# A change to a kernel

A Trainium2 kernel in raw Bass. Each change is traced through the code before it is run; then its result is given, and at the end why.

## The inputs

From the reference program:

~~~python
D_MODEL = 1024
BATCH = 1
SEQ = 512
DEPTH = 2
HEAD_DIM = 64
ATTN_W = D_MODEL // 2
N_Q_HEADS = ATTN_W // HEAD_DIM
N_KV_HEADS = N_Q_HEADS // 4
GQA_GROUP = N_Q_HEADS // N_KV_HEADS
KV_W = N_KV_HEADS * HEAD_DIM
CONV_W = D_MODEL // 4
CONV_HEADS = CONV_W // HEAD_DIM
CONV_K = 3
FFT_W = D_MODEL // 4
FFT_GROUP_DIM = 64
FFT_GROUPS = FFT_W // FFT_GROUP_DIM
MIX_W = ATTN_W + CONV_W + FFT_W
IN_SIZES = (ATTN_W, KV_W, KV_W, ATTN_W, CONV_W, CONV_W, CONV_W, CONV_W, FFT_W, FFT_W)
IN_W = sum(IN_SIZES)
GRID_W = 64
ROPE_THETA = 10000.0
ROPE_HALF = HEAD_DIM // 2
Q_BLOCK = 128
RMS_EPS = 1e-6
LN_EPS = 1e-5
DEEPNORM_ALPHA = (2 * DEPTH) ** 0.25
DEEPNORM_BETA = (8 * DEPTH) ** -0.25
ADA_SCALE = 0.1
N_EVEN = (DEPTH + 1) // 2
N_ODD = DEPTH // 2
D_FF = 2816
FFN_RES = 0.5
NORM_EPS = 1e-6
CHUNK = 64
CONV_W_2 = 4
GLA_HEADS = 4
GLA_DK = 64
GLA_DV = 128
GLA_LORA = 16
GLA_GATE_NORM = 16.0
GLA_QK = GLA_HEADS * GLA_DK
GLA_V = GLA_HEADS * GLA_DV
GDN_HEADS = 4
GDN_DK = 128
def setup_inputs(seed=0):
    out = dict(first_inputs(seed))
    for name, value in second_inputs(seed + 1).items():
        if name != "x":
            out[name + "_2"] = value
    return out
def setup_inputs(seed=0):
    import zlib
    import numpy as np
    out = dict(_drawn_inputs(seed))
    spreads = {}
    factors = {'b_ada': 4.133,
     'q_gain': 8.0,
     'k_gain': 8.0,
     'rwkv_a0_2': 3.509,
     'rwkv_k_k_2': 12.143,
     'rwkv_ln_w_2': 2.96,
     'rwkv_ln_b_2': 6.693,
     'lru_ba_2': 64.0,
     'lru_bx_2': 45.066,
     'lru_conv_b_2': 3.206}
    for name, (base, spread) in spreads.items():
        noise = np.random.default_rng([zlib.crc32(name.encode()), seed]).standard_normal(out[name].shape)
        drawn = base * np.exp(spread * noise) if base else spread * noise
        out[name] = __import__('jax').numpy.asarray(drawn.astype(out[name].dtype))
    for name, factor in factors.items():
        out[name] = (out[name] * factor).astype(out[name].dtype)
    return out
~~~

## The kernel

This version passes the check below. Parts that the changes do not touch are left out, as marked.

~~~python
from contextlib import ExitStack
import numpy as np
import concourse.bass as bass
from concourse import mybir
F32 = mybir.dt.float32
F32R = mybir.dt.float32r
ALU = mybir.AluOpType
ACT = mybir.ActivationFunctionType
AX_X = mybir.AxisListType.X
P = 128
D = 1024
T = 512
# ... lines 13 to 16 left out
CH = 64
# ... lines 18 to 26 left out
LEVELS = 6
# ... lines 28 to 77 left out
CSTS = [("ident", P), ("onesD", P), ("cos", T), ("sin", T), ("reset", T), ("incl", P), ("strict", P),
        *[(f"{m}c", CH) for m in ("ident", "incl", "strict", *[f"lev{b}" for b in range(LEVELS)])], ("hidec", CH), ("ones128", P), ("ones1", P),
# ... lines 80 to 93 left out
    def signal(step=None):
# ... lines 95 to 104 left out
def write_program(nc, known, x_in, w_k, w_d0, w_d1, w_shift, w_ada, c_in, vec_in, cst_in, small_in, dft_in, out):
    with ExitStack() as ctx:
# ... lines 107 to 122 left out
        GATE = sb("silu_gate", [P, 4, T])
# ... lines 124 to 128 left out
        STATE = sb("state", [P, 4 * P])
        NORM = sb("norm_columns", [P, 12])
        PS = [ctx.enter_context(nc.psum_tensor(f"bank{i}", [P, T], F32)) for i in range(8)]
# ... lines 132 to 148 left out
        pe_signal, pe_so_far, pe_done = step_counter("pe", sem("pe_steps"), known, seen)
        act_signal, act_so_far, act_done = step_counter("act", sem("act_steps"), known, seen)
        dve_signal, dve_so_far, dve_done = step_counter("dve", sem("dve_steps"), known, seen)
        def v(name, j=0):
            return VEC[:, VCOL[name] + j:VCOL[name] + j + 1]
        def cst(name, a=0, b=None):
            c, n = CCOL[name]
            return CST[:, c + a:c + (n if b is None else b)]
# ... lines 157 to 168 left out
        def col(tt, w=P):
# ... lines 170 to 205 left out
        for q, half in enumerate(HALVES):
            FFN_GROUPS += [("pair", q, p, w) for p in range(half) for w in range(2)]
# ... lines 208 to 231 left out
        LOWER, SCORE, STATE_KEPT = [tile(28), tile(29)], [tile(30), tile(31)], tile(27)
        DXS, DXT = [tile(25), tile(26)], [cst("cos"), cst("sin")]
        DNT, DNXS = [tile(9), tile(10)], [cst("sel"), STATE[:]]
# ... lines 235 to 247 left out
        KEYED = [tile(i) for i in (32, 33, 34, 35)]
        Z = [tile(40), tile(41), cst("sin"), cst("sel")]
        XS, XT = [tile(12), tile(22)], [tile(23), cst("cos")]
        NT, NXS = [GATE[:, 0, :], GATE[:, 1, :]], [GATE[:, 2, :], GATE[:, 3, :]]
# ... lines 252 to 254 left out
        def by_head(ap):
            return ap.rearrange("p (h c) -> p h c", c=CH)
        def mask_heads(name):
            return cst(name + "c").unsqueeze(1).broadcast_to([P, 8, CH])
# ... lines 259 to 330 left out
        def _(pe):
            def mm(o, lhsT, rhs, start=True, stop=True):
                return pe.matmul(o, lhsT, rhs, start=start, stop=stop, skip_group_check=True)
            def step(ins, *name):
                ins.then_inc(*pe_signal(name if len(name) > 1 else name[0]))
# ... lines 336 to 405 left out
            def spread(norm):
                pe.wait_ge(*dve_done("rstd", norm))
                for tt in range(TT):
                    ins = mm(PS[7][:, col(tt)], RSTD[:, 0, 4 + tt:5 + tt].broadcast_to([P, P]), cst("ident"))
# ... lines 410 to 415 left out
            def layer_norm(norm):
# ... lines 417 to 426 left out
                elif norm[0] == "ln":
# ... lines 428 to 439 left out
                    for tt in range(TT):
                        ins = mm(PS[6][:, col(tt)], NORM[:, 8 + tt:9 + tt].broadcast_to([P, P]), cst("ident"))
# ... lines 442 to 456 left out
            def token_major(name, t0, n, bank):
                for t in range(n):
                    pe.wait_ge(tile_copied, COPIED[name] + t0 + t + 1)
                    for tt in range(TT):
                        ins = pe.transpose(PS[bank + t][:, col(tt)], tile(t0 + t)[:, col(tt)], cst("ident"))
                    step(ins, "turn", name, t)
            def first_block(l):
# ... lines 464 to 503 left out
                def scores(p):
# ... lines 505 to 515 left out
                    step(ins, "score", l, p)
                def turn(p, s):
# ... lines 518 to 522 left out
                    for st in range(TT):
                        ins = pe.transpose(PS[4 + s][:, col(st)], probs(p, s)[:, col(st)], cst("ident"))
# ... lines 525 to 615 left out
            def ffn(f):
# ... lines 617 to 626 left out
                for q, half in enumerate(HALVES):
# ... lines 628 to 632 left out
                    for j in range(first, 2 * half):
# ... lines 634 to 640 left out
                    u0, n = UNIT0[f"down{f}{q}"], half // 2
                    for t in range(KT):
                        bank_free("down", q, t)
                        for part in range(2):
# ... lines 645 to 647 left out
                            for k in range(n):
# ... lines 649 to 651 left out
                                ins = product(o, wh[:, col(k)], wl[:, col(k)], HID[:, x, :], HID[:, 12 + x, :],
                                              x == 0, x == half - 1)
                            ins.then_inc(unit_used, 1)
                post_rms(f)
            def even_mixer():
# ... lines 657 to 675 left out
                def decay_inputs():
                    pe.wait_ge(*act_done("gate", 1))
                    pick = cst("ident", DA_ROW, DA_ROW + 64).rearrange("p (w x) -> p w x", w=2)[:, :, 0:4]
# ... lines 679 to 690 left out
                def turn_values(h):
# ... lines 692 to 694 left out
                    for tt in range(TT):
                        ins = pe.transpose(PS[5 + h % 2][:, col(tt)], tile(GV + h)[:, col(tt)], cst("ident"))
                    step(ins, "vtok", h)
                def turn_gla_keys():
                    for j in range(2):
                        pe.wait_ge(*dve_done("kdec", j))
                        for tt in range(TT):
                            ins = pe.transpose(PS[3 + j][:, col(tt)], tile(27 + j)[:, col(tt)], cst("ident"))
# ... lines 703 to 744 left out
                def turn_keys(h):
# ... lines 746 to 754 left out
                    for tt in range(TT):
                        ins = pe.transpose(bank[:, col(tt)], tile(DK + h)[:, col(tt)], cst("ident"))
# ... lines 757 to 765 left out
                def decay_rows(g):
# ... lines 767 to 769 left out
                    step(mm(PS[3 + g].rearrange("p (h c) -> p h c", c=CH), cst("ident"),
# ... lines 771 to 777 left out
                def spread_head(c, h):
                    for tt in range(TT):
                        ins = mm(PS[7][:, col(tt)], small(c)[:, 4 * tt + h:4 * tt + h + 1].broadcast_to([P, P]), cst("ident"))
# ... lines 781 to 801 left out
                                         tile(DK + h)[:, col(c, CH)], BIG[:, DK + h:DK + h + 5:4, col(c, CH)])
                        step(ins, "dkq", tt)
                def each_block():
                    for x in range(2):
# ... lines 806 to 830 stand in the diff
                        pe.wait_ge(*dve_done("dqk", h - 1))
                    else:
                        pe.wait_ge(*dve_done("glascaled", 2))
                    spread_head(C_EGC, h)
                def turn_delta_values(h):
                    pe.wait_ge(*(act_done("dvtok", h - 1) if h else dve_done("dqk", 3)))
                    pe.wait_ge(*act_done("dsilu", 8 + h))
                    for tt in range(TT):
                        ins = pe.transpose(PS[7][:, col(tt)], tile(DV + h)[:, col(tt)], cst("ident"))
# ... lines 840 to 849 left out
                        mm(PS[6][:, h * P + r:h * P + r + CH], STATE[:, col(h)], tile(DQ + h)[:, col(c, CH)],
                           start=(h == 0 and r == 0), stop=False)
                def solved(c):
                    tt, r = c // 2, slice(CH * (c % 2), CH * (c % 2) + CH)
# ... lines 854 to 861 stand in the diff
                    step(ins, "dx", c)
                def to_state(c):
                    tt, r = c // 2, slice(CH * (c % 2), CH * (c % 2) + CH)
                    pe.wait_ge(*act_done("dv", c))
# ... lines 866 to 873 left out
                def delta_squares(tt):
# ... lines 875 to 877 left out
                    for h in range(4):
                        at = 4 * tt + h
                        ins = mm(PS[3 if tt == 3 else 7][:, at:at + 1], DXS[tt % 2][:, col(h)], cst("ones128", 0, 1))
                    step(ins, "dms", tt)
                def delta_scale(tt):
# ... lines 883 to 885 left out
                    for h in range(4):
                        at = 4 * tt + h
                        ins = mm(ROW_BANK[tt][:, col(h)], small(C_RSTD)[:, at:at + 1].broadcast_to([P, P]), cst("ident"))
                    step(ins, "drows", tt)
                leading_units(u0, [dense_bank(name, j)[:] for j in range(LEAD)], name)
                for j in range(LEAD, U_SOLVE):
# ... lines 892 to 938 left out
                    elif j == 21:
                        gla_scale(2)
                    if j not in (15, 19):
                        part(j, 6 if j == 10 else 5 if j == 18 else 4, KT)
# ... lines 943 to 950 stand in the diff
                    nx(0, level)
                    nx(1, level)
                    if level % 2:
                        part(u, 4, 6)
# ... lines 955 to 1069 left out
            def rwkv():
# ... lines 1071 to 1082 left out
                def tokens(tt):
                    for q in TOKEN_ORDER[tt > 0]:
# ... lines 1085 to 1089 left out
                        for j in range(4):
                            ins = pe.transpose(PS[4 + q][:, col(j)], tile(base + j)[:, col(tt)], cst("ident"))
                        step(ins, "rtok", tt, q)
                def each_matrix():
                    for j in range(4):
                        for s in range(2):
                            for r in (0, CH):
                                yield j, s, r, hc(2 * j + s)
                def key_values(tt):
                    pe.wait_ge(*act_done("rtok", tt, 0))
                    pe.wait_ge(*dve_done("raak", tt))
# ... lines 1101 to 1132 stand in the diff
                    step(ins, "rw", tt)
                    if tt < 2:
                        pe.wait_ge(*act_done("rtok", 3, g))
                    else:
                        pe.wait_ge(*dve_done("ruc", 3))
                    for j, s, r, h in each_matrix():
                        ins = mm(PS[4 + g][r:r + CH, h], XT[g][r:r + CH, h], Z[tt][r:r + CH, h])
                    step(ins, "ru", tt)
# ... lines 1141 to 1146 left out
                    return ins
                def from_state(c):
                    if c == 0:
                        return
                    tt, r = c // 2, CH * (c % 2)
                    pe.wait_ge(*act_done("rw", tt))
                    pe.wait_ge(*dve_done("rstate", c - 1))
                    if c == 4:
                        pe.wait_ge(*act_done("ru", 3))
                    for j in range(4):
                        for s in range(2):
                            f = slice(CH * s, CH * s + CH)
                            ins = mm(PS[4 + s][r:r + CH, col(j, CH)], tile(24 + j)[f, col(c, CH)], STATE[f, col(j, CH)])
                    step(ins, "rws", c)
                    pe.wait_ge(*pe_done("ryc", c - 1))
# ... lines 1162 to 1168 left out
                def to_state(c):
                    tt, r = c // 2, CH * (c % 2)
                    pe.wait_ge(*(dve_done("ruc", c) if c else act_done("ru", 0)))
# ... lines 1172 to 1228 left out
                for tt in range(1, TT):
                    matrices(tt)
                    key_values(tt - 1)
                    tokens(tt)
# ... lines 1233 to 1240 stand in the diff
                        nx(a, level)
                        nx(b, level)
                        if together:
                            from_state(c)
# ... lines 1245 to 1302 left out
        def _(act):
            def a(o, i, func, *name, bias=0.0, scale=1.0, chain=True, accum=None):
                extra = {} if accum is None else {"accum_out": accum}
                ins = nc.scalar.activation(o, i, func, bias=bias, scale=scale, **extra)
                ins.then_inc(*act_signal((name if len(name) > 1 else name[0]) if name else None))
                if chain:
                    act.wait_ge(*act_so_far())
# ... lines 1310 to 1313 left out
            def kept_rstd(norm):
                act.wait_ge(*pe_done("spread", norm))
                a(RSTD[:, 1, :], PS[7][:], ACT.Copy, "rstd", norm, chain=False)
# ... lines 1317 to 1325 left out
            def shifted_squares(k, l):
                act.wait_ge(*dve_done("xs", ("pln", l), k))
# ... lines 1328 to 1337 left out
            def following_norm(l):
# ... lines 1339 to 1344 left out
                a(NORM[:, 8:12], PS[0][:, 0:T:P], ACT.Copy, "mean", norm, chain=False)
                a(NORM[:, 0:4], PS[0][:, 0:T:P], ACT.Square, "off", norm, chain=False)
                variance_root(norm)
            def high(u):
# ... lines 1349 to 1354 left out
                nc.scalar.activation(WH[:, u % SPLIT, 0:w], RING[:, u % SLOTS, 0:w], ACT.Copy).then_inc(unit_high, 1)
            def split_tiles(name, source, after=None):
                for k in range(KT):
                    act.wait_ge(*(after or dve_done("t", name, k)))
                    a(H[:, k, :], source(k), ACT.Copy, "t", name, k, chain=False)
            def project(name, dest=None, scale=None):
                u0, c0 = UNIT0[name], COPIED[name]
                for j in range(COUNT[name]):
                    if dest is not None:
# ... lines 1364 to 1368 left out
                        nc.scalar.activation(tile(dest + j), dense_bank(name, j)[:], ACT.Copy,
                                             scale=1.0 if scale is None else scale(j)).then_inc(tile_copied, 1)
                    high(u0 + j + SPLIT)
                    if name.startswith("firstout"):
                        l = int(name[8])
                        if j == 4:
                            act.wait_ge(*pe_done("mean4", ("pln", l)))
                            a(tile(18), PS[6][:], ACT.Copy, "mean4", ("pln", l), scale=2.0, chain=False)
# ... lines 1377 to 1393 left out
            def pre_norm(name, w, after):
                for k in range(KT):
                    act.wait_ge(*after(k))
                    a(H[:, k, :], X[:, k, :], ACT.Copy, "t", name, k, scale=v("nw", w * 8 + k), chain=False)
                    a(tile(k), X[:, k, :], ACT.Square, "sq", name, k, chain=False)
            def turned(name, t0, n, bank):
                for t in range(n):
                    act.wait_ge(*pe_done("turn", name, t))
                    a(tile(t0 + t), PS[bank + t][:], ACT.Copy, "turn", name, t, chain=False)
            def first_block(l):
# ... lines 1404 to 1413 left out
                for j in range(K0, FILLING):
                    evict(j, ACT.Copy)
# ... lines 1416 to 1421 left out
                def turned_probs(p, s):
# ... lines 1423 to 1425 left out
                    a(BIG[:, 24 + 4 * s:28 + 4 * s, col(p % 4)], by_tt(PS[4 + s][:]), ACT.Copy, "pT", l, p, s, chain=False)
                def ft(tt):
                    act.wait_ge(*pe_done("ft", l, tt))
                    a(tile(TURNED_BY_FT[tt]), PS[6 + tt][:], ACT.Copy, "ft", l, tt, chain=False)
                def high_of_output(k):
                    act.wait_ge(*(dve_done("yattn", l, k) if k < 4 else dve_done("conv", l, k - 4) if k < 6 else
                                  dve_done("four", l, k - 6)))
                    a(H[:, k, :], tile(Y_FIRST[k]), ACT.Copy, "t", f"firstout{l}", k, chain=False)
                for p in range(PAIRS + 1):
                    if p % 2 == 0 and 2 <= p <= 12:
                        if p == 2:
                            act.wait_ge(*dve_done("rope", l, 4))
                        evict(FILLING + p // 2 - 1, ACT.Copy)
                    if p == 12:
                        act.wait_ge(*dve_done("conv", l, 1))
                        act.wait_ge(*pe_done("fmix", l))
                        a(GATE[:, 2, :], PS[6][:], ACT.Copy, "fmix", l, chain=False)
# ... lines 1443 to 1462 left out
            def ffn(f):
                for q, half in enumerate(HALVES):
# ... lines 1465 to 1469 left out
                    for p in range(half):
# ... lines 1471 to 1478 left out
                        a(HID[:, p, :], GATE[:, 2 + p % 2, :], ACT.Copy, "hidden", f, q, p, chain=False)
                    if q == 1:
                        root_table()
                    for t in range(KT):
# ... lines 1483 to 1485 left out
                        if q == 0:
                            act.wait_ge(unit_used, down + 2 * t + 2)
                            a(tile(24 + t), ffn_bank("down", 0, t)[:], ACT.Copy, "downed", f, 0, t, chain=False)
# ... lines 1489 to 1493 left out
            def even_mixer():
# ... lines 1495 to 1522 left out
                def turned_values(h):
                    act.wait_ge(*pe_done("vtok", h))
                    a(tile(GV + h), PS[5 + h % 2][:], ACT.Copy, "vtok", h, chain=False)
                def turned_gla_keys():
                    for j in range(2):
                        act.wait_ge(*pe_done("kdT", j))
                        a(tile(25 + j), PS[3 + j][:], ACT.Copy, "kdT", j, chain=False)
                def first_tap(j):
# ... lines 1531 to 1534 left out
                    a(tile(y), tile(EVEN_TILE[j]), ACT.Copy, "tap", t, scale=v("gdnconv", 36 + t), chain=False)
# ... lines 1536 to 1541 left out
                def turned_keys(h):
# ... lines 1543 to 1546 left out
                    for tt in range(TT):
                        a(GATE[:, h, col(tt)], bank[:, col(tt)], ACT.Copy, *(("kdec", h) if tt == TT - 1 else ()),
                          scale=small(C_KDEC)[:, 4 * tt + h:4 * tt + h + 1], chain=False)
                def gla_output(h):
                    act.wait_ge(*pe_done("o", "gla", h))
# ... lines 1552 to 1559 stand in the diff
                        a(tile(DV + h)[:, col(tt)], PS[7][:, col(tt)], ACT.Copy, *(("dvtok", h) if tt == TT - 1 else ()),
                          scale=small(C_KLEN)[:, 4 * tt + h:4 * tt + h + 1], chain=False)
                def silu_of(j):
                    act.wait_ge(tile_copied, c0 + j + 1)
                    a(tile(EVEN_TILE[j]), tile(EVEN_TILE[j]), ACT.Silu, "silu", j, chain=False)
                def solved(c):
                    tt, r = c // 2, slice(CH * (c % 2), CH * (c % 2) + CH)
                    act.wait_ge(*pe_done("dx", c))
                    a(BIG[r, DV:DV + 4, col(tt)], by_tt(PS[4][r, :]), ACT.Copy, "dv", c, chain=False)
                def output(tt):
# ... lines 1570 to 1572 left out
                    a(DXS[tt % 2], PS[6][:], ACT.Square, chain=False)
                    a(BIG[:, DQ:DQ + 4, col(tt)], by_tt(PS[6][:]), ACT.Copy, "dsq", tt, chain=False)
# ... lines 1575 to 1612 left out
                    if j == 18:
                        for g in range(2):
                            act.wait_ge(*dve_done("fade0", g))
                            a(FADE[g], FADE[g], ACT.Exp, "fade", g, chain=False)
# ... lines 1617 to 1628 stand in the diff
                        high(u0 + j + SPLIT)
                        if level == 5:
                            turned_delta_values(3)
                        silu_of(j)
# ... lines 1633 to 1646 left out
                def split(k):
                    act.wait_ge(*(dve_done("y", k) if k < 4 else dve_done("dscaled", 3)))
                    a(H[:, k, :], tile(Y_MIX[0][k]), ACT.Copy, "t", "mixout0", k, chain=False)
# ... lines 1650 to 1660 left out
            def odd_projection():
# ... lines 1662 to 1688 left out
                for j in range(N_ODD):
# ... lines 1690 to 1704 left out
                    else:
# ... lines 1706 to 1709 left out
                        a(tile(SHIFTED[j]), raw(j), ACT.Copy, "kept", j, scale=KEPT[:, SHIFTED[j]:SHIFTED[j] + 1],
# ... lines 1711 to 1754 left out
            def rwkv():
                for tt in range(TT):
                    if tt:
# ... lines 1758 to 1760 left out
                        a(Z[tt - 1], PS[4][:], ACT.Copy, "rz", tt - 1, chain=False)
                    else:
                        act.wait_ge(*dve_done("bonus", 3))
                    for q in TOKEN_ORDER[tt > 0]:
                        base = TOKENS[q][1]
                        act.wait_ge(*pe_done("rtok", tt, q))
                        a(BIG[:, base:base + 4, col(tt)], by_tt(PS[4 + q][:]), ACT.Copy, "rtok", tt, q, chain=False)
# ... lines 1768 to 1770 left out
                act.wait_ge(*pe_done("rz", 3))
                a(Z[3], PS[4][:], ACT.Copy, "rz", 3, chain=False)
                def output(tt):
                    act.wait_ge(*pe_done("ryc", 2 * tt + 1))
                    a(BIG[:, 0:4, col(tt)], by_tt(PS[7][:]), ACT.Copy, "ry", tt, chain=False)
# ... lines 1776 to 1783 stand in the diff
                        act.wait_ge(*pe_done("rw", tt))
                        for odd in range(2):
                            a(BIG[:, 24:28, tt * P + CH * odd:tt * P + CH * odd + CH],
                              by_head(PS[2 * (tt % 2) + 1 - odd][:, 0:256]), ACT.Copy,
                              *(("rw", tt) if odd else ()), chain=False)
                        act.wait_ge(*pe_done("ru", tt))
                        a(Z[tt], PS[4 + tt % 2][:], ACT.Copy, "ru", tt, chain=False)
                def high_of_lru(k):
                    a(H[:, k, :], tile(Y_MIX[1][k]), ACT.Copy, "t", "mixout1", k, chain=False)
# ... lines 1793 to 1798 left out
                def high_of_output(tt):
                    act.wait_ge(*dve_done("rfinal", tt))
                    if tt < 3:
                        a(H[:, 4:8, col(tt)], BIG[:, 0:4, col(tt)], ACT.Copy, "ty", tt, chain=False)
                    else:
                        for j in range(4):
                            a(H[:, 4 + j, col(tt)], tile(j)[:, col(tt)], ACT.Copy, "t", "mixout1", 4 + j, chain=False)
# ... lines 1806 to 1826 left out
            for l in range(DEPTH):
                if l:
                    following_norm(l)
                else:
# ... lines 1831 to 1836 left out
                    for side in range(2):
                        act.wait_ge(*pe_done("modrow", side))
                        a(GATE[0:1, 2 + side, :], PS[side][0:1, :], ACT.Copy, "modrow", side, chain=False)
# ... lines 1840 to 1867 left out
        def _(dve):
            ve = nc.vector
            def d(ins, *name, chain=True, pair=False):
                ins.then_inc(*dve_signal((name if len(name) > 1 else name[0]) if name else None))
                steps, value = dve_so_far()
                if pair:
                    dve.wait_ge(steps, value - 1)
                elif chain:
                    dve.wait_ge(steps, value)
# ... lines 1877 to 1931 left out
            def residual_norm(l):
                norm = ("pln", l)
                d(ve.tensor_tensor(tile(15), X[:, 7, :], tile(18), ALU.subtract), "xs", norm, KT - 1)
# ... lines 1935 to 2048 left out
            def first_block(l):
# ... lines 2050 to 2108 left out
                for p in range(PAIRS + 1):
# ... lines 2110 to 2112 left out
                    if p < PAIRS:
                        dve.wait_ge(*pe_done("score", l, p))
# ... lines 2115 to 2146 left out
            def residual(l):
                norm = ("pln", l)
                def shifted(k):
                    d(ve.tensor_tensor(tile(8 + k), X[:, k, :], tile(18), ALU.subtract), "xs", norm, k, chain=False)
# ... lines 2151 to 2191 left out
            def ffn(f):
# ... lines 2193 to 2196 left out
                for q, half in enumerate(HALVES):
                    up, down = UNIT0[f"ffn{f}{q}"], UNIT0[f"down{f}{q}"]
                    for p in range(half):
# ... lines 2200 to 2226 left out
            def even_mixer():
# ... lines 2228 to 2262 left out
                def decay_rows():
                    for g in range(2):
                        d(ve.tensor_tensor(by_head(GC_ROWS[g]), two_tts(g, small(C_GC)), mask_heads("ident"), ALU.mult),
# ... lines 2266 to 2296 left out
                def fade_difference(g):
                    dve.wait_ge(*pe_done("gcrows", g))
                    d(ve.tensor_tensor(by_head(FADE[g]), by_head(PS[3 + g][:]), two_tts(g, small(C_GC)), ALU.subtract),
                      "fade0", g, chain=False)
                def fade_masked():
                    for g in range(2):
                        dve.wait_ge(*act_done("fade", g))
                        d(ve.tensor_tensor(by_head(FADE[g]), by_head(FADE[g]), two_tts(g, small(C_D)), ALU.mult), chain=(g == 1))
# ... lines 2305 to 2307 left out
                def key_products(tt):
                    dve.wait_ge(*pe_done("dkq", tt))
                    kq = PS[3 + tt].rearrange("p (h x c) -> p h x c", h=4, x=2)
                    at = slice(256 * (tt % 2), 256 * (tt % 2) + 256)
                    fade = by_head(FADE[tt // 2][:, at])
# ... lines 2313 to 2342 stand in the diff
                        d(ve.tensor_tensor(tile(x + h), tile(x + h), PS[7][:], ALU.mult), *(("dqk", h) if x == DQ else ()),
                          chain=False)
                def from_values(c):
                    tt, r = c // 2, slice(CH * (c % 2), CH * (c % 2) + CH)
# ... lines 2347 to 2382 left out
                for j in range(U_SOLVE):
# ... lines 2384 to 2417 left out
                        fade_masked()
                        query_lengths()
                        gla_scaled(0)
                    elif 20 <= j <= 21:
# ... lines 2422 to 2435 stand in the diff
                        scaled(U_SOLVE + level // 2)
                for c in range(NCH):
                    if c:
                        from_values(c)
# ... lines 2440 to 2613 left out
            def rwkv():
                dve.wait_ge(unit_used, UNIT0["mix1"] + N_ODD)
                for tt in range(TT):
# ... lines 2617 to 2629 left out
                    for s in range(2):
                        masked(by_head(GATE[:, tt, 256 * s:256 * s + 256]), 2 + s, 1, "strict", *(("raak", tt) if s else ()))
                    for s in range(2):
                        masked(by_head(KEYED[tt][:, 256 * s:256 * s + 256]), s, 1, "strict")
                    dve.wait_ge(*pe_done("rtok", tt, 2))
                    for s in range(2):
# ... lines 2636 to 2673 stand in the diff
                    tt, r = c // 2, slice(CH * (c % 2), CH * (c % 2) + CH)
                    dve.wait_ge(*act_done("ru", tt))
                    dve.wait_ge(*pe_done("rws", c))
                    for s in range(2):
                        z = Z[tt][r, 256 * s:256 * s + 256]
                        d(ve.tensor_tensor(z, z, PS[4 + s][r, 0:256], ALU.add), *(("ruc", c) if s else ()), chain=False)
                def new_state(c):
# ... lines 2681 to 2691 left out
                    if c < NCH - 2:
                        decay = STAT[:, 2, :].rearrange("p (j c) -> p j c", c=NCH)[:, :, c + 1:c + 2]
                        d(ve.tensor_tensor(by_head(STATE[:, 256:512]), by_head(STATE[:, 0:256]),
                                           decay.broadcast_to([P, 4, CH]), ALU.mult))
                low(UNIT0["mixout1"] + 3)
                for half in range(2):
# ... lines 2698 to 2716 stand in the diff
                      "h", "mixout1", k, chain=False)
                def group_norm(tt, stage):
                    y = BIG[:, 0:4, col(tt)]
                    if stage == 0:
# ... lines 2721 to 2803 left out
def _weights(a):
# ... lines 2805 to 2813 left out
    def ffn(i, j):
        at = 0
        for half, down in zip(HALVES, (down0, down1)):
            f = slice(at * P, (at + half) * P)
            g, u = _units(a["ffn_w_gate_2"][i, j][:, f]), _units(a["ffn_w_up_2"][i, j][:, f])
            k_units.append(np.stack([g, u], 1).reshape(2 * half, P, UNIT))
            w = a["ffn_w_down_2"][i, j][f].reshape(2, half // 2, P, KT, P)
            down.append(w.transpose(3, 0, 2, 1, 4).reshape(2 * KT, P, half // 2 * P))
            at += half
# ... lines 2823 to 2887 left out
def _constants():
# ... lines 2889 to 2893 left out
    half = 32
    inv_freq = (f32(1.0) / (f32(10000.0) ** (np.arange(0, half, 2, dtype=f32) / f32(half)))).astype(f32)
    row, column = np.arange(T) // 64, np.arange(T) % 64
    p = np.arange(P)
    position = np.where((p % 64 < half)[:, None], row, column).astype(f32)
# ... lines 2899 to 2909 left out
    put("ident", np.eye(P))
    put("incl", same & (query >= key))
    put("strict", same & (query > key))
    blocks = {name: out[0:CH, CCOL[name][0]:CCOL[name][0] + CH] for name in ("ident", "incl", "strict")}
# ... lines 2914 to 2920 stand in the diff
    put("onesD", 1.0 / D)
    put("ones128", 1.0 / P)
    put("ones1", 1.0)
    put("blk1", (key // 64 == query // 64))
# ... lines 2925 to 2973 left out
~~~

## The check

Each version is built for the chip and then run in the instruction-level simulator with its race detector on. The run must end, and the outputs must be finite and agree with the reference within bounds. A version can fail by a data race, a semaphore race, a deadlock, NaN or inf, wrong values, a read of memory that it has not written, or a refusal by the build. The simulator fills memory that was never written with NaN and refuses most reads of bytes that still belong to an earlier tile.

## Change 1, to the kernel above

~~~diff
--- before.py
+++ after.py
@@ -806,25 +806,23 @@
                         for h in range(4):
                             for r in (0, CH):
                                 yield r, dhead(x, h)
+                def to_sum(g):
+                    pe.wait_ge(*dve_done("dxt", g))
+                    pe.wait_ge(*dve_done("score", 3))
+                    for r in (0, CH):
+                        mm(PS[4 + 2 * g][r:r + CH, :], cst("identc")[r:r + CH, :], DXT[g][r:r + CH, :], stop=False)
                 def nx(g, b):
-                    if b:
-                        pe.wait_ge(*dve_done("dxs", g, b - 1))
-                    else:
-                        pe.wait_ge(*dve_done("dnT", g, 0))
-                        pe.wait_ge(*dve_done("score", 3))
+                    pe.wait_ge(*dve_done("dxs", g, b - 1))
                     for r, x in each_block():
-                        ins = mm(PS[3 + 2 * g][r:r + CH, x], DNT[g][r:r + CH, x],
-                                 DXS[g][r:r + CH, x] if b else cst("identc")[r:r + CH, :])
+                        ins = mm(PS[3 + 2 * g][r:r + CH, x], LOWER[g][r:r + CH, x], DXS[g][r:r + CH, x])
                     step(ins, "dnx", g, b)
                 def xnx(g, b):
-                    pe.wait_ge(*act_done("dnx", g, b))
-                    pe.wait_ge(*dve_done("dxt", g, b - 1))
-                    if b < LEVELS - 1:
-                        for r, x in each_block():
-                            ins = mm(PS[3 + 2 * g][r:r + CH, x], DXT[g][r:r + CH, x], DNXS[g][r:r + CH, x])
-                        step(ins, "dxs", g, b)
+                    pe.wait_ge(*dve_done("dnx", g, b))
+                    if b > 1:
+                        pe.wait_ge(*act_done("dxt", g, b - 1))
                     for r, x in each_block():
-                        ins = mm(PS[4 + 2 * g][r:r + CH, x], DNXS[g][r:r + CH, x], DXT[g][r:r + CH, x])
+                        ins = mm(PS[4 + 2 * g][r:r + CH, x], DNXS[g][r:r + CH, x], DXT[g][r:r + CH, x],
+                                 start=False, stop=(b == LEVELS - 1))
                     step(ins, "dxt", g, b)
                 def decay_query_key(h):
                     if h:
@@ -854,8 +852,8 @@
                     if c:
                         pe.wait_ge(*dve_done("dvv", c))
                     else:
-                        pe.wait_ge(*dve_done("dxt", 0, LEVELS - 1))
-                        pe.wait_ge(*dve_done("dxt", 1, LEVELS - 1))
+                        pe.wait_ge(*act_done("dxt", 0, LEVELS - 1))
+                        pe.wait_ge(*act_done("dxt", 1, LEVELS - 1))
                         pe.wait_ge(*act_done("dvtok", 3))
                     for h in range(4):
                         ins = mm(PS[4][r, col(h)], DXT[tt // 2][r, dhead(tt, h)], tile(DV + h)[r, col(tt)])
@@ -943,8 +941,8 @@
                     if j == LEAD:
                         rms_of(("pre", name), (tile(0), dve_done("sum", name)))
                 u = U_SOLVE
-                nx(0, 0)
-                nx(1, 0)
+                to_sum(0)
+                to_sum(1)
                 decay_query_key(0)
                 part(u, 0, 4)
                 for level in range(1, LEVELS):
@@ -1101,32 +1099,31 @@
                     for j, s, r, h in each_matrix():
                         ins = mm(PS[4][r:r + CH, h], GATE[r:r + CH, tt, h], token_head(8, tt, r, j, s))
                     step(ins, "rz", tt)
+                def to_sum(tt):
+                    g = tt % 2
+                    pe.wait_ge(*dve_done("xt", tt))
+                    if tt >= 2:
+                        pe.wait_ge(*act_done("rw", tt - 2))
+                    for r in (0, CH):
+                        mm(PS[2 * g + 1][r:r + CH, :], cst("identc")[r:r + CH, :], XT[g][r:r + CH, :], stop=False)
                 def nx(tt, b):
                     g = tt % 2
-                    if b:
-                        pe.wait_ge(*dve_done("xs", tt, b - 1))
-                    else:
-                        pe.wait_ge(*dve_done("nT", tt, 0))
-                        if tt >= 2:
-                            pe.wait_ge(*act_done("rw", tt - 2))
+                    pe.wait_ge(*dve_done("xs", tt, b - 1))
                     for j, s, r, h in each_matrix():
-                        ins = mm(PS[2 * g][r:r + CH, h], NT[g][r:r + CH, h],
-                                 XS[g][r:r + CH, h] if b else cst("identc")[r:r + CH, :])
+                        ins = mm(PS[2 * g][r:r + CH, h], KEYED[tt][r:r + CH, h], XS[g][r:r + CH, h])
                     step(ins, "nx", tt, b)
                 def xnx(tt, b):
                     g = tt % 2
-                    pe.wait_ge(*act_done("nx", tt, b))
-                    pe.wait_ge(*dve_done("xt", tt, b - 1))
-                    if b < LEVELS - 1:
-                        for j, s, r, h in each_matrix():
-                            ins = mm(PS[2 * g][r:r + CH, h], XT[g][r:r + CH, h], NXS[g][r:r + CH, h])
-                        step(ins, "xs", tt, b)
+                    pe.wait_ge(*dve_done("nx", tt, b))
+                    if b > 1:
+                        pe.wait_ge(*act_done("xt", tt, b - 1))
                     for j, s, r, h in each_matrix():
-                        ins = mm(PS[2 * g + 1][r:r + CH, h], NXS[g][r:r + CH, h], XT[g][r:r + CH, h])
+                        ins = mm(PS[2 * g + 1][r:r + CH, h], NXS[g][r:r + CH, h], XT[g][r:r + CH, h],
+                                 start=False, stop=(b == LEVELS - 1))
                     step(ins, "xt", tt, b)
                 def solve(tt):
                     g = tt % 2
-                    pe.wait_ge(*dve_done("xt", tt, LEVELS - 1))
+                    pe.wait_ge(*act_done("xt", tt, LEVELS - 1))
                     for j, s, r, h in each_matrix():
                         ins = mm(PS[2 * g + (r == 0)][CH * s:CH * s + CH, col(j, CH)], token_head(24, tt, r, j, s),
                                  XT[g][r:r + CH, h])
@@ -1233,8 +1230,8 @@
                 key_values(TT - 1)
                 for half in range(2):
                     a, b = 2 * half, 2 * half + 1
-                    nx(a, 0)
-                    nx(b, 0)
+                    to_sum(a)
+                    to_sum(b)
                     for level in range(1, LEVELS):
                         c = level - 1
                         together = half == 1 and c < 4
@@ -1552,8 +1549,8 @@
                     a(tile(GV + h), PS[3 + h][:], ACT.Copy, chain=False)
                     a(GSQ[h], PS[3 + h][:], ACT.Square, "glasq", h, chain=False)
                 def inverse_copy(g, level):
-                    act.wait_ge(*pe_done("dnx", g, level))
-                    a(DNXS[g], PS[3 + 2 * g][:], ACT.Copy, "dnx", g, level, chain=False)
+                    act.wait_ge(*pe_done("dxt", g, level))
+                    a(DXT[g], PS[4 + 2 * g][:], ACT.Copy, "dxt", g, level, chain=False)
                 def turned_delta_values(h):
                     act.wait_ge(*pe_done("dvtok", h))
                     for tt in range(TT):
@@ -1617,12 +1614,13 @@
                 silu_of(U_DZ)
                 silu_squares(U_DV + 3)
                 for level in range(1, LEVELS):
+                    if level == 5:
+                        turned_delta_values(1)
                     inverse_copy(0, level)
                     inverse_copy(1, level)
                     if level == 4:
                         turned_delta_values(0)
                     elif level == 5:
-                        turned_delta_values(1)
                         turned_delta_values(2)
                     if level % 2:
                         j = U_SOLVE + level // 2
@@ -1776,8 +1774,8 @@
                 for half in range(2):
                     for level in range(1, LEVELS):
                         for tt in (2 * half, 2 * half + 1):
-                            act.wait_ge(*pe_done("nx", tt, level))
-                            a(NXS[tt % 2], PS[2 * (tt % 2)][:], ACT.Copy, "nx", tt, level, chain=False)
+                            act.wait_ge(*pe_done("xt", tt, level))
+                            a(XT[tt % 2], PS[2 * (tt % 2) + 1][:], ACT.Copy, "xt", tt, level, chain=False)
                         if half == 1 and level in (3, 5):
                             output(level // 2 - 1)
                     for tt in (2 * half, 2 * half + 1):
@@ -2313,30 +2311,18 @@
                     d(stt(by_head(LOWER[tt // 2][:, at]), kq[:, :, 0, :], -1.0, fade, ALU.mult, ALU.mult), chain=False)
                     d(ve.tensor_tensor(by_head(SCORE[tt // 2][:, at]), kq[:, :, 1, :], fade, ALU.mult), "score", tt,
                       chain=(tt == 3))
-                def level_mask(g, b):
-                    d(ve.tensor_tensor(by_head(DNT[g]), by_head(LOWER[g]), mask_heads(f"lev{b}"), ALU.mult), "dnT", g, b,
-                      chain=(b == 0))
                 def start_inverse(g):
-                    level_mask(g, 0)
-                    d(ve.tensor_tensor(by_head(DXT[g]), by_head(DNT[g]), mask_heads("ident"), ALU.add), "dxt", g, 0, chain=False)
-                def first_level(g):
-                    dve.wait_ge(*pe_done("dnx", g, 0))
-                    dve.wait_ge(*dve_done("dxt", g, 0))
-                    level_mask(g, 1)
-                    d(ve.tensor_tensor(by_head(DXS[g]), by_head(PS[3 + 2 * g][:]), mask_heads("ident"), ALU.add), "dxs", g, 0,
-                      chain=False)
-                def next_mask(g, b):
+                    d(ve.tensor_tensor(by_head(DNT[g]), by_head(LOWER[g]), mask_heads("lev0"), ALU.mult))
+                    d(ve.tensor_tensor(by_head(DXT[g]), by_head(DNT[g]), mask_heads("ident"), ALU.add), "dxt", g)
+                    d(ve.transpose(DXS[g], DXT[g]), "dxs", g, 0, chain=False)
+                def masked_product(g, b):
+                    dve.wait_ge(*pe_done("dnx", g, b))
+                    d(ve.tensor_tensor(by_head(DNXS[g]), by_head(PS[3 + 2 * g][:]), mask_heads(f"lev{b}"), ALU.mult),
+                      "dnx", g, b, chain=False)
+                def turned_sum(g, b):
                     if b < LEVELS - 1:
-                        dve.wait_ge(*pe_done("dnx", g, b))
-                        level_mask(g, b + 1)
-                def update(g, b):
-                    if b < LEVELS - 1:
-                        dve.wait_ge(*pe_done("dxs", g, b))
-                        dve.wait_ge(*dve_done("dxs", g, b - 1))
-                        d(ve.tensor_tensor(DXS[g], DXS[g], PS[3 + 2 * g][:], ALU.add), "dxs", g, b, chain=False)
-                    dve.wait_ge(*pe_done("dxt", g, b))
-                    dve.wait_ge(*dve_done("dxt", g, b - 1))
-                    d(ve.tensor_tensor(DXT[g], DXT[g], PS[4 + 2 * g][:], ALU.add), "dxt", g, b, chain=False)
+                        dve.wait_ge(*pe_done("dxt", g, b))
+                        d(ve.transpose(DXS[g], PS[4 + 2 * g][:]), "dxs", g, b, chain=False)
                 def decayed(h):
                     dve.wait_ge(*pe_done("rows", C_EGC, h))
                     for x in (DK, DQ):
@@ -2422,14 +2408,12 @@
                         gla_scaled(j - 19)
                     if j - 1 in EVEN_CONV:
                         taps(j - 1)
-                first_level(0)
-                first_level(1)
                 decayed(0)
                 for level in range(1, LEVELS):
-                    next_mask(0, level)
-                    next_mask(1, level)
-                    update(0, level)
-                    update(1, level)
+                    masked_product(0, level)
+                    masked_product(1, level)
+                    turned_sum(0, level)
+                    turned_sum(1, level)
                     if level <= 3:
                         decayed(level)
                     if level % 2:
@@ -2636,38 +2620,24 @@
                         at = slice(tt * P + CH * s, tt * P + CH * s + CH)
                         masked(BIG[:, 28:32, at], s, 0, "incl")
                         masked(BIG[:, 4:8, at], 2 + s, 0, "incl", *(("rmasked", tt) if s else ()))
-                def level_mask(tt, b):
-                    g = tt % 2
-                    d(ve.tensor_tensor(by_head(NT[g]), by_head(KEYED[tt]), mask_heads(f"lev{b}"), ALU.mult), "nT", tt, b,
-                      chain=(b == 0))
                 def start_inverse(tt):
                     g = tt % 2
                     dve.wait_ge(*(pe_done("ru", tt - 2) if tt >= 2 else pe_done("rz", 3)))
                     if tt < 2:
                         dve.wait_ge(*dve_done("rmasked", 3))
-                    level_mask(tt, 0)
-                    d(ve.tensor_tensor(by_head(XT[g]), by_head(NT[g]), mask_heads("ident"), ALU.add), "xt", tt, 0,
-                      chain=False)
-                def first_level(tt):
+                    d(ve.tensor_tensor(by_head(NT[g]), by_head(KEYED[tt]), mask_heads("lev0"), ALU.mult))
+                    d(ve.tensor_tensor(by_head(XT[g]), by_head(NT[g]), mask_heads("ident"), ALU.add), "xt", tt)
+                    d(ve.transpose(XS[g], XT[g]), "xs", tt, 0, chain=False)
+                def masked_product(tt, b):
                     g = tt % 2
-                    dve.wait_ge(*pe_done("nx", tt, 0))
-                    dve.wait_ge(*dve_done("xt", tt, 0))
-                    level_mask(tt, 1)
-                    d(ve.tensor_tensor(by_head(XS[g]), by_head(PS[2 * g][:]), mask_heads("ident"), ALU.add), "xs", tt, 0,
-                      chain=False)
-                def next_mask(tt, b):
-                    if b < LEVELS - 1:
-                        dve.wait_ge(*pe_done("nx", tt, b))
-                        level_mask(tt, b + 1)
-                def update(tt, b):
+                    dve.wait_ge(*pe_done("nx", tt, b))
+                    d(ve.tensor_tensor(by_head(NXS[g]), by_head(PS[2 * g][:]), mask_heads(f"lev{b}"), ALU.mult),
+                      "nx", tt, b, chain=False)
+                def turned_sum(tt, b):
                     g = tt % 2
                     if b < LEVELS - 1:
-                        dve.wait_ge(*pe_done("xs", tt, b))
-                        dve.wait_ge(*dve_done("xs", tt, b - 1))
-                        d(ve.tensor_tensor(XS[g], XS[g], PS[2 * g][:], ALU.add), "xs", tt, b, chain=False)
-                    dve.wait_ge(*pe_done("xt", tt, b))
-                    dve.wait_ge(*dve_done("xt", tt, b - 1))
-                    d(ve.tensor_tensor(XT[g], XT[g], PS[2 * g + 1][:], ALU.add), "xt", tt, b, chain=False)
+                        dve.wait_ge(*pe_done("xt", tt, b))
+                        d(ve.transpose(XS[g], PS[2 * g + 1][:]), "xs", tt, b, chain=False)
                 def add_state(c):
                     if c == 0:
                         return
@@ -2698,19 +2668,17 @@
                     a, b = 2 * half, 2 * half + 1
                     start_inverse(a)
                     start_inverse(b)
-                    first_level(a)
-                    first_level(b)
                     for level in range(1, LEVELS):
                         c = level - 1
                         together = half == 1 and c < 4
-                        next_mask(a, level)
-                        next_mask(b, level)
+                        masked_product(a, level)
+                        masked_product(b, level)
                         if together:
                             add_state(c)
-                        update(a, level)
+                        turned_sum(a, level)
                         if together:
                             new_state(c)
-                        update(b, level)
+                        turned_sum(b, level)
                 def low_of_lru(k):
                     dve.wait_ge(*act_done("t", "mixout1", k))
                     d(ve.tensor_tensor(H[:, KT + k, :], tile(Y_MIX[1][k]), H[:, k, :].bitcast(F32), ALU.subtract),
@@ -2914,7 +2882,7 @@
     for b in range(LEVELS):
         w = 1 << b
         level = (key // (2 * w) == query // (2 * w)) & (key // w % 2 == 0) & (query // w % 2 == 1)
-        blocks[f"lev{b}"] = level[0:CH, 0:CH]
+        blocks[f"lev{b}"] = level[0:CH, 0:CH] if b == 0 else level[0:CH, 0:CH].T
     for name, block in blocks.items():
         put(name + "c", np.concatenate([block, block], 0))
     put("hidec", np.where(p[:, None] % CH > np.arange(CH)[None, :], -1e30, 0.0))
~~~

### Trace

1. Diff hunks, in order.
 - PE delta: `to_sum(g)` copies DXT into PS[4+2g]. `nx` reads LOWER and DXS into PS[3+2g]. `xnx` accumulates into PS[4+2g], and the "dxs" product is gone.
 - PE `solved`: waits `act_done("dxt", g, 5)`.
 - PE calls: `to_sum(0)`, `to_sum(1)` replace `nx(g, 0)`.
 - PE rwkv: the same change with KEYED, XS, XT, NXS and PS[2g], PS[2g+1].
 - ACT delta: `inverse_copy` now copies PS[4+2g] to DXT after PE "dxt". `turned_delta_values(1)` moves ahead of the copies at level 5.
 - ACT rwkv: copies PS[2g+1] to XT after PE "xt". `output(level // 2 - 1)` stays after both copies.
 - DVE, both mixers: masked product into DNXS/NXS, and 32x32 transposes into DXS/XS.
 - Constants: lev1 to lev5 are transposed, lev0 is kept.

2. Algebra. LOWER is [key, query], the transpose of N. `nx` gives LOWER.T @ DXS = N X, laid out [query, key]. Before level b, X is block diagonal with blocks of w = 2^b, so masking N X at the odd/even block pair equals masking N first. The mask must be [query, key], hence `.T`. lev0 still masks LOWER itself in [key, query], hence no transpose. Then DNXS.T @ DXT = (X N_b X)^T is added to X^T. Correct for b = 1, 3 and 5.

3. Does a DVE transpose of [128, 512] give X? The Trainium skill's VectorE page says it transposes 32x32 blocks independently. DXS is made from X after level 0 (blocks of 2) and after b = 1 to 4 (blocks up to 32). `if b < LEVELS - 1` stops before 64-wide blocks. Every off-diagonal 32x32 block is zero, so block transposes are the full transpose.

4. PSUM bits. `to_sum` uses start=True once for rows 0-63 and once for 64-127, which are separate quadrants, over 512 columns. All bits are set there, and later `start=False` matmuls add. The identity times XT puts X^T there first. Bank 4 is read at tt = 1 by `key_products` and bank 6 at tt = 3; `dve_done("score", 3)` closes both. In rwkv, banks 1 and 3 were read by the masked steps before "rmasked" 3, which `start_inverse` waits on before "xt". For tt = 2 and 3, `act_done("rw", tt - 2)` covers the copies. The accumulator starts cleanly.

5. Delta hazards, b = 2. `nx(g,2)` waits "dxs" g,1. DVE issues "dnx" g,1 before it, so the bank read is done. `xnx(g,2)` waits `dve_done("dnx", g, 2)`, later than the DVE read of PS[4+2g] at b = 1, and `act_done("dxt", g, 1)`, later than the ACT read. ACT overwrites DXT only after PE "dxt" g,2, so PE reads have ended. At b = 1 the DXT data is covered by `dve_done("dxt", g)` in `to_sum`. DNXS is rewritten after `pe_done("dnx", g, b)`, which PE completes after the previous `xnx`. Closed.

6. Is there an ACT/DVE pair on one bank? After `pe_done("dxt", g, b)`, ACT reads PS[4+2g] and DVE reads the same bank, b = 1 to 4, with nothing between them. The Trainium skill's PSUM page says that read against read of one bank and quadrant also raises a collision on the chip. No data hazard exists, since both only read. Whether the simulator counts it is not settled by the printed code. This stays a possible fault.

7. Delta queue cycles. ACT now waits for `xnx(1, level)` instead of `nx(1, level)`, so any PE wait before that `xnx` on ACT work issued after the copies would close a cycle. `turn_delta_values(2)` waits `act_done("dvtok", 1)`, and `turned_delta_values(1)` moves ahead of the copies at level 5. The PE placement at levels 4 and 5 is left out. `part(u, 4, 6)` uses a unit already begun. No cycle is shown here.

8. The same question for rwkv, half = 1, a = 2, b = 3. Printed PE order per level: `nx(a, level)`, `nx(b, level)`, then `if together: from_state(c)` with c = level - 1, and only then the left-out lines that hold both `xnx`. Level 1 has c = 0, which returns. Level 2 has c = 1. Level 3 has c = 2, so tt = 1.

9. What does c = 2 need? `output(tt)` on ACT waits `pe_done("ryc", 2 * tt + 1)` and copies all 512 columns of PS[7] to `BIG[:, 0:4, col(tt)]`. PS[7] therefore holds one tt at a time: chunks 0 and 1, then chunks 2 and 3 in the same columns. The first write for c = 2 overwrites chunk 0, and must follow the copy "ry" 0. `from_state` ends with `pe.wait_ge(*pe_done("ryc", c - 1))`, followed by left-out lines; a wait on the previous output chunk fits the state's part of the output in PS[7]. The exact line waiting on "ry" is left out, but some wait is needed for the passing version to be race-free.

10. Where is "ry" 0 on ACT? At level 3 ACT runs the copies for tt = 2 and tt = 3, then `if half == 1 and level in (3, 5): output(level // 2 - 1)`, giving `output(0)`. Before the change those copies waited `pe_done("nx", 2, 3)` and `pe_done("nx", 3, 3)`, both issued before `from_state(2)`, so ACT could reach `output(0)`. Now they wait `pe_done("xt", 2, 3)` and `pe_done("xt", 3, 3)`, issued by `xnx` after `from_state(2)`.

11. Resulting chain: PE in `from_state(2)` stands on "ry" 0; ACT stands on "xt" 2,3 ahead of `output(0)`; `xnx(2, 3)` is behind the PE wait. If the wait is instead in `to_state(2)`, the DVE order `turned_sum(a)`, `new_state(c)`, `turned_sum(b)` suggests that call sits before `xnx(b)`, and the ACT copy of tt = 3 still blocks. Level 5 is harmless, as c = 4 is outside the loop. No ACT line was moved here, unlike in the delta mixer.

12. Other places: `solve` waits `act_done("xt", tt, 5)`, the last XT writer; `start_inverse` for tt = 2 waits "ru" 0, after which XT, XS and NXS are unread. `start_inverse` for tt = 2 aside, DXS (tiles 25, 26) is now first written in the delta mixer's `start_inverse`, and its earlier readers are in left-out lines.

13. Weighing: algebra and bits hold. The strongest fault is the PE/ACT cycle at rwkv level 3, certain on every schedule if the "ry" wait is where PS[7] reuse demands. The unordered reads of one bank come second. The forecast is a hang.

Verdict before the run: it deadlocks (chance of passing: 30 in 100).

### Result

The version failed with a data race.

~~~text
PsumBankConflict: PSUM bank conflict (core 0): Activation READ(bank4) and the earlier DVE READ(bank4) both use PSUM bank 4, partitions 0-31, and nothing orders them: the earlier instruction is DVE instruction #1043 and engine Activation is only synchronized with DVE instructions through #1041.
Prior Instruction I-20682 : DVE StreamTranspose wait:S[pe_steps]>=202 out=[dt.float32@work_set+12800:[[24576, 128], [1, 512]]] in=[dt.float32@bank4_set:[[512, 128], [1, 512]]]  update:S[dve_steps]++1
Current Instruction I-16545 : ACT Activation wait:S[pe_steps]>=202 out=[dt.float32@constants_set+256:[[4608, 128], [1, 512]]] in=[dt.float32@bank4_set:[[512, 128], [1, 512]], 0, 1, 0] func=ActivationFunctionType.Copy  update:S[act_steps]++1
~~~

## Trying a fix

Step 6 found this: bank 4 is PS[4], #1041 is likely `masked_product(0, b)`, and #1043 the transpose in `turned_sum(0, b)`. The transposes, bank 4's and rwkv's, must follow ACT's copy. Separately, steps 10 and 11's likely cycle needs `output` ahead of the "xt" copies.

~~~diff
--- before.py
+++ after.py
@@ -1774,9 +1774,9 @@
                 for half in range(2):
                     for level in range(1, LEVELS):
+                        if half == 1 and level in (3, 5):
+                            output(level // 2 - 1)
                         for tt in (2 * half, 2 * half + 1):
                             act.wait_ge(*pe_done("xt", tt, level))
                             a(XT[tt % 2], PS[2 * (tt % 2) + 1][:], ACT.Copy, "xt", tt, level, chain=False)
-                        if half == 1 and level in (3, 5):
-                            output(level // 2 - 1)
                     for tt in (2 * half, 2 * half + 1):
                         act.wait_ge(*pe_done("rw", tt))
@@ -2322,5 +2322,5 @@
                 def turned_sum(g, b):
                     if b < LEVELS - 1:
-                        dve.wait_ge(*pe_done("dxt", g, b))
+                        dve.wait_ge(*act_done("dxt", g, b))
                         d(ve.transpose(DXS[g], PS[4 + 2 * g][:]), "dxs", g, b, chain=False)
                 def decayed(h):
@@ -2637,5 +2637,5 @@
                     g = tt % 2
                     if b < LEVELS - 1:
-                        dve.wait_ge(*pe_done("xt", tt, b))
+                        dve.wait_ge(*act_done("xt", tt, b))
                         d(ve.transpose(XS[g], PS[2 * g + 1][:]), "xs", tt, b, chain=False)
                 def add_state(c):
~~~

ACT's copy follows PE's product, so the new wait covers both, and the next `xnx` still waits for a DVE step after the transpose. The old `update` also depended on an ACT copy of its level, so the DVE wait likely closes no cycle. `output(0)` needs "ryc" 1, which `from_state(2)` requires anyway. The left-out PE placement of the delta value turns at levels 4 and 5 is the main remaining risk; a pass is likelier. Chance of passing: 76 in 100.

The patched version passed the check.

The run confirms that DVE's wait for ACT's copy orders the two readers and that nothing else fails the check; the patched version was not run on a chip. The patch cures the fault: the unordered reads of one bank by the transpose and ACT's copy were the collision. For the collision alone either order of the two reads would do, so the try's "must follow ACT's copy" is too strict. Moving `output` ahead rests on a guess at left-out lines, as the try's "likely" says, and no run tested that hunk alone.

## Why change 1 failed

The deciding rule is in the message and on the Trainium skill's PSUM page: two engines on one bank and quadrant collide, reads against reads included. A chip is exposed too, since colliding reads can return wrong data.

The passing kernel let ACT copy PS[3+2g], which DVE read from level 1 on only after PE "dxs", issued behind `act_done("dnx", g, b)`. Only DVE read PS[4+2g] for the updates.

The trace in hindsight. Step 6 found the exact pair and the rule, then called it "a possible fault" because the checker's treatment was "not settled by the printed code". Nothing printed ordered the two reads. Its "No data hazard exists, since both only read" is false, since a read that collides with another read can return wrong data. It also does not name the same pair in `rwkv`, on PS[2g+1]. The even mixer's solve is also reached before `rwkv`, so step 13 ranked the two wrongly.

Steps 9 to 11 rest on a wait for "ry" 0 that is inferred, not printed. Step 13 calls the hang certain only if that wait stands where step 9 puts it: the hang is likely, not run. The patched version avoids it in any case, since `output(level // 2 - 1)` now precedes the copies of that level.

Step 12 missed another lost order. The old `xnx(2, 1)` waited for `act_done("nx", 2, 1)`, which ACT issues after its "ru" 1 copy from PS[5]. In change 1 `xnx(2, 1)` waits only for DVE, and in the printed waits nothing puts that copy before `from_state(1)` writes PS[5]: a likely second race, not run. The patched version restores the order through its new wait: `nx(2, 2)`, ahead of `from_state(1)` on PE, waits for "xs" 2,1, which now follows ACT's "xt" 2,1 and so its "ru" 1 copy.

To carry over. When a change lets a second engine read or write a PSUM bank and quadrant that another engine uses, look for an order between the two accesses, direct or through other engines; a shared wait on the producer does not order two readers. When a wait on an engine is dropped, also list the earlier work of that engine which it covered.
